# A change to a kernel

A Trainium2 kernel in Tile. Each change is traced through the code before it is run; then its result is given, and at the end why.

## The inputs

From the reference program:

~~~python
D_MODEL = 1024
BATCH = 1
SEQ = 512
DEPTH = 2
DEC_BATCH = 8
DEC_SEQ = 1
PAST_LEN = 4096
PAGE_SIZE = 128
N_AB = (DEPTH + 1) // 2
N_C = DEPTH // 2
D_S5 = D_MODEL // 2
S5_GROUP = 16
S5_GROUPS = D_S5 // S5_GROUP
S5_STATE = 64
D_HG = D_MODEL // 2
HG_DK = 128
HG_HEADS = D_HG // HG_DK
HG_DV = D_HG // HG_HEADS
HG_CHUNK = 16
D_AB_IN = D_S5 + 4 * D_HG
D_CONF = D_MODEL
CONF_W = 31
N_MEM = 256
X_HEADS = 4
X_HEAD_DIM = D_MODEL // X_HEADS
D_FF = ((8 * D_MODEL // 3 + 127) // 128) * 128
FFN_W = 3
EPS = 1e-6
N_NORMS = 7
NG_MIX_PRE, NG_MIX_POST, NG_X_PRE, NG_X_POST, NG_FFN_PRE, NG_FFN_POST, NG_MEM = range(N_NORMS)
kernel_name = 'hybrid_s5_hgrn2_conformer_decoder_step'
~~~

The reference program's inputs, by name, type and shape:

~~~text
x_prompt: float32 [1, 512, 1024]
x_sample: float32 [8, 1, 1024]
cache_mem_k: float32 [2, 8, 256, 4, 256]
cache_mem_v: float32 [2, 8, 256, 4, 256]
state_s5_re: float32 [1, 8, 32, 64]
state_s5_im: float32 [1, 8, 32, 64]
state_hgrn: float32 [1, 8, 4, 128, 128]
state_conf: float32 [1, 8, 30, 1024]
state_ffn: float32 [2, 8, 2, 2816]
mem_prompt: float32 [1, 256, 1024]
norm_gains: float32 [2, 7, 1024]
w_ab_in: float32 [1, 1024, 2560]
w_ab_out: float32 [1, 1024, 1024]
s5_lambda_re: float32 [1, 32, 64]
s5_lambda_im: float32 [1, 32, 64]
s5_b_re: float32 [1, 32, 64, 16]
s5_b_im: float32 [1, 32, 64, 16]
s5_c_re: float32 [1, 32, 16, 64]
s5_c_im: float32 [1, 32, 16, 64]
s5_d: float32 [1, 512]
s5_log_dt: float32 [1, 32]
s5_w_glu: float32 [1, 512, 512]
s5_b_glu: float32 [1, 512]
hg_lb_logits: float32 [1, 512]
hg_gnorm: float32 [1, 512]
w_conf_in: float32 [1, 1024, 2048]
conf_dw: float32 [1, 31, 1024]
conf_dw_b: float32 [1, 1024]
conf_ln_g: float32 [1, 1024]
conf_ln_b: float32 [1, 1024]
w_conf_out: float32 [1, 1024, 1024]
w_xq: float32 [2, 1024, 1024]
w_xk: float32 [2, 1024, 1024]
w_xv: float32 [2, 1024, 1024]
w_xo: float32 [2, 1024, 1024]
w_ffn_in: float32 [2, 1024, 5632]
ffn_dw: float32 [2, 3, 2816]
ffn_dw_b: float32 [2, 2816]
w_ffn_out: float32 [2, 2816, 1024]
~~~

## The kernel

This version passes the check below. Parts that the changes do not touch are left out, as marked.

~~~python
import math
from contextlib import ExitStack
import numpy as np
import concourse.bass as bass
import concourse.tile as tile
from concourse import mybir
F32 = mybir.dt.float32
F32R = mybir.dt.float32r
I32 = mybir.dt.int32
AF = mybir.ActivationFunctionType
ALU = mybir.AluOpType
AX = mybir.AxisListType
PSUM = bass.MemoryType.PSUM
DRAM = bass.MemoryType.DRAM
P = 128
D = 1024
KC = D // P
LP = 512
NB = 8
NT = LP + NB
HALVES = ((256, 0, 256), (512, 256, 264))
HMAX = 264
TAIL = 3
FTAIL = 5
VP = (4, 1, 1)
RQ = (0,)
RF = ()
RC = ()
CUT0 = (2, 1)
CUTC = (2, 1)
CUTQ = (0, 1)
CUTF = (2, 1)
GW = ()
HGRN = (('t', 0), ('L', (0, 1, 2, 3)), 0, ('L', (0, 1, 2, 3)), ('s', 0), ('t', 1), ('q', 0), 1, ('L', (0, 1, 2, 3)), ('s', 1), 2, ('q', 1), ('L', (0, 1, 2, 3)), ('t', 2), ('s', 2), ('q', 2), ('L', (0, 1, 2, 3)), ('L', (0, 1, 2, 3)), ('M',), ('o', 0), ('t', 3), ('L', (0, 1, 2, 3)), ('s', 3), ('q', 3), ('K', 0), 3, ('V', 0), ('K', 1), ('K', 2), ('V', 1), ('o', 2), ('N', 0), ('N', 1), 4, ('K', 3), ('V', 2), 5, ('V', 3), ('N', 2), ('N', 3), ('R',))
MEMN = (-1, -1, -1, -1)
MEMG = ((0, 1, 2, 3), ())
CPAIR = (1, 3)
NE = "VG"
LG = ((0, 0, 0), (0, 0, 0), (0, 1, 1))
POOL_TAPS = {1: 31, 4: 31, 6: 15}
CSTEP = 13
FILL = (4, 1, 6, 3)
NSOP = 7
START = (0, (0, 2, 0), 1, (2, 2, 0), (4, 4, 0), 2, (0, 4, 1), (4, 4, 1))
CVP = (0, 1, 0, 1, 0, 1, 0, 1, 0, 1, 0, 1, 0, 0, 0, 1)
SAFTER = ((), (), (), (0, 1), (2, 3), (4,), (5,), (6,))
ATT = 'p0 p1 s7 t0 m0 p2 t1 b0 b1 v0 b2 b3 p3 t2 b4 b5 t3 b6 b7 f0 v1'
DIRECT1 = 4
POOL_X = (3, 6, 7)
NPART = 6
DEPTH = 2
NM = 256
XH = 4
NFF = 22
QUARTERS = ((0, 6), (6, 12), (12, 17), (17, 22))
CW = 31
EPS = 1e-6
NG = 32
TS5 = 8
NK5 = LP // TS5
U5 = NK5 + 2 * NB
H5 = NK5 + NB
HH = 4
G_MIX_PRE, G_MIX_POST, G_X_PRE, G_X_POST, G_FFN_PRE, G_FFN_POST, G_MEM = range(7)
_col = [0]
def _cols(n):
    a = _col[0]
    _col[0] += n
    return a
PC_G = _cols(DEPTH * 7 * KC)
PC_D = _cols(4)
PC_BG = _cols(4)
PC_LB = _cols(4)
PC_GN = _cols(4)
PC_CW = _cols(CW * KC)
PC_CB = _cols(KC)
PC_LG = _cols(KC)
PC_LNB = _cols(KC)
PC_FW = _cols(DEPTH * 3 * NFF)
PC_FB = _cols(DEPTH * NFF)
NPAR = _col[0]
_col[0] = 0
S_LR, S_LI, S_DT = _cols(16), _cols(16), _cols(16)
S_BR, S_BI, S_CR, S_CI = _cols(256), _cols(256), _cols(256), _cols(256)
S_H0 = _cols(256)
NS5P = _col[0]
NCONST = 256 + 128 + 8 + 1 + 8 + 8 + 1
NSLAB = 21
def trunk(ctx, tc, I, O, dbg=None):
    nc = tc.nc
    V, A, G, T = nc.vector, nc.scalar, nc.gpsimd, nc.tensor
    const = ctx.enter_context(tc.tile_pool(name="const", bufs=1))
    xres = ctx.enter_context(tc.tile_pool(name="xres", bufs=1))
    slabs = ctx.enter_context(tc.tile_pool(name="slabs", bufs=NSLAB))
    wpool = ctx.enter_context(tc.tile_pool(name="wpool", bufs=3))
    small = ctx.enter_context(tc.tile_pool(name="small", bufs=4))
    psA = ctx.enter_context(tc.tile_pool(name="psA", bufs=3, space=PSUM))
    psB = ctx.enter_context(tc.tile_pool(name="psB", bufs=2, space=PSUM))
    def slab(name, dt=F32, n=NT):
        return slabs.tile([P, n], dt, tag="slab", name=name)
    def halves(t):
        return [t[:, c0:c0 + m] for _, c0, m in HALVES]
    def xslab(name, hv):
        return slabs.tile([P, HMAX], F32R, tag="xn", name=name, bufs=32)[:, :HALVES[hv][2]]
    def pa(name):
        return psA.tile([P, 1024], F32, tag="pa", name=name)
    def pb(name):
        return psB.tile([P, 512], F32, tag="pb", name=name)
    def act(out, in_, f, **kw):
        return A.activation(out, in_, f, **kw)
    def preload(f, src):
        t = small.tile([P, 1], F32, tag="tab", name="tab", bufs=1)
        act(t, src[:, 0:1], f, scale=0.0, bias=eps)
    def tt(e, out, a, b, op):
        e.tensor_tensor(out, a, b, op=op)
    def stt(out, in0, s, in1, op0, op1):
        V.scalar_tensor_tensor(out, in0, s, in1, op0=op0, op1=op1)
    def ts(e, out, in0, s1, s2, op0, op1=None):
        if op1 is None:
            e.tensor_scalar(out, in0, s1, None, op0=op0)
        else:
            e.tensor_scalar(out, in0, s1, s2, op0=op0, op1=op1)
    MUL, ADD, SUB = ALU.mult, ALU.add, ALU.subtract
    def f32(t):
        return t.bitcast(F32)
    par = const.tile([P, NPAR], F32, name="par")
    cst = const.tile([P, NCONST], F32, name="cst")
    ident = cst[:, 0:128]
    ident_pad = cst[:, 0:256]
    ones = cst[:, 256:384]
    bmask = cst[:, 384:392]
    eps = cst[:, 392:393]
    tmask = cst[:, 393:401]
    qmask = cst[:, 401:409]
    sign = cst[:, 409:410]
    xt = xres.tile([P, KC, NT], F32, name="x")
    x = [xt[:, c] for c in range(KC)]
    def gain(l, kind, c):
        a = PC_G + (l * 7 + kind) * KC + c
        return par[:, a:a + 1]
    def pcol(base, c):
        return par[:, base + c:base + c + 1]
    def raw_w(src, nk=KC, n=P):
        raw = wpool.tile([P, nk, n], F32, tag="wraw", name="wraw", bufs=3)
        nc.sync.dma_start(raw, src)
        return raw
    def load_w(src, lo_eng=None, nk=KC, n=P, pool=None):
        raw = wpool.tile([P, nk, n], F32, tag="wraw", name="wraw", bufs=3)
        nc.sync.dma_start(raw, src)
        hi, lo = [], []
        step = nk if pool else (nk + 1) // 2
        for k0 in range(0, nk, step):
            m = min(step, nk - k0)
            if pool:
                h, w = (pool.tile([P, m, n], F32R, tag=t, name=t, bufs=FTAIL) for t in ("twh", "twl"))
            else:
                h = wpool.tile([P, m, n], F32R, tag="whi", name="whi", bufs=6)
                w = wpool.tile([P, m, n], F32R, tag="wlo", name="wlo", bufs=6)
            act(h, raw[:, k0:k0 + m], AF.Copy)
            tt(lo_eng or V, w, raw[:, k0:k0 + m], f32(h), SUB)
            hi += [h[:, k] for k in range(m)]
            lo += [w[:, k] for k in range(m)]
        return hi, lo
    def mm(ps, w, acts, hvs=(0, 1), last=True, first=True):
        wh, wl = w
        n = len(acts)
        for k, (hi, lo) in enumerate(acts):
            for i, (a, b) in enumerate(((wh, hi), (wh, lo), (wl, hi))):
                for hv in hvs:
                    o, _, m = HALVES[hv]
                    T.matmul(ps[:, o:o + m], a[k], b[hv],
                             start=first and k == 0 and i == 0,
                             stop=last and k == n - 1 and i == 2)
        return ps[:, 256:256 + NT]
    def project_first(acts, ws, raw=(), nrm=None, cut=0):
        pss = [pa("pf") for _ in ws]
        if nrm is not None:
            nrm.gather()
        for part in (slice(0, 2), slice(2, None)):
            for hv in range(2):
                for k in range(len(acts)):
                    for ps, w in list(zip(pss, ws))[part]:
                        mm(ps, (w[0][k:k + 1], w[1][k:k + 1]), acts[k:k + 1], (hv,),
                           first=k == 0, last=k == len(acts) - 1)
                if nrm is not None and (part.start or 0, hv) == cut:
                    nrm.finish()
        out = [ps[:, 256:256 + NT] for ps in pss]
        for i in raw:
            t = slab("raw")
            act(t, out[i], AF.Copy)
            out[i] = t
        return out
    def column_sums(accs, hv, issued=None):
        m = HALVES[hv][2]
        b = pb("pcs")
        for i, a in enumerate(accs):
            ins = T.matmul(b[:, :m], ones, a, start=i == 0, stop=i == len(accs) - 1)
        if issued is not None:
            issued.append(ins.ins if hasattr(ins, "ins") else ins)
        return b[:, :m]
    def rstd(accs, n, hv, y, s_, issued=None):
        y, s_ = halves(y)[hv], halves(s_)[hv]
        rstd_of(column_sums(accs, hv, issued), n, y, s_)
    def rstd_of(ps, n, y, s_):
        act(y, ps, AF.Abs_reciprocal_sqrt, scale=1.0 / n, bias=eps)
        act(s_, y, AF.Square, scale=math.sqrt(0.5 / n))
        stt(s_, ps, n * EPS, s_, ADD, MUL)
        V.scalar_tensor_tensor(y, s_, 1.5, y, op0=SUB, op1=MUL, reverse0=True)
    class Sum:
        def __init__(self, n, engines=(G,), direct=1):
            self.n, self.engines, self.direct = n, engines, direct
            self.i, self.accs = [0, 0], [{}, {}]
        def add(self, sq, hvs=(0, 1)):
            i = self.i[hvs[0]]
            e = i if i >= self.n - self.direct else self.engines[i % len(self.engines)]
            for hv in hvs:
                self.i[hv] += 1
            if len(hvs) == 1 and self.direct and hvs[0] and i >= self.n - DIRECT1:
                self.accs[1][i] = sq
            elif e not in self.accs[hvs[0]]:
                for hv in hvs:
                    self.accs[hv][e] = sq
            elif len(hvs) == 2:
                tt(e, self.accs[0][e], self.accs[0][e], sq, ADD)
            else:
                a = halves(self.accs[hvs[0]][e])[hvs[0]]
                tt(V if self.direct else e, a, a, halves(sq)[hvs[0]], ADD)
        def parts(self, hv):
            return [halves(a)[hv] for a in self.accs[hv].values()]
    def half_split(src, g, name, hv, lo_eng=None):
        hi, lo = xslab(name + "h", hv), xslab(name + "l", hv)
        if g is None:
            act(hi, src, AF.Copy)
            tt(lo_eng or V, lo, src, f32(hi), SUB)
        else:
            act(hi, src, AF.Copy, scale=g)
            stt(lo, src, g, f32(hi), MUL, SUB)
        return hi, lo
    def split(src, g, name, lo_eng=None):
        a, b = [half_split(halves(src)[hv], g, name, hv, lo_eng) for hv in range(2)]
        return [a[0], b[0]], [a[1], b[1]]
    class Norm:
        def __init__(self, l, kind):
            self.l, self.kind = l, kind
            self.xs = [([None, None], [None, None]) for _ in range(KC)]
            self.sum = Sum(KC, tuple({'V': V, 'G': G}[c] for c in NE), 0)
            self.sq = [None] * KC
        def piece(self, c, hv):
            hi, lo = half_split(halves(x[c])[hv], gain(self.l, self.kind, c), "xn", hv)
            self.xs[c][0][hv], self.xs[c][1][hv] = hi, lo
        def squares(self, c, hv):
            if self.sq[c] is None:
                self.sq[c] = slab("sq")
            act(halves(self.sq[c])[hv], halves(x[c])[hv], AF.Square)
            self.sum.add(self.sq[c], (hv,))
        def gather(self):
            for hv in range(2):
                for c in range(KC):
                    self.squares(c, hv)
        def finish(self):
            self.r, s_ = slab("rstd"), slab("rs")
            for hv in range(2):
                rstd(self.sum.parts(hv), D, hv, self.r, s_)
# ... lines 264 to 267 left out
        def load(n):
            if n in part:
                return load_w(w_of(n)[:, 4:8], nk=4)
            return load_w(w_of(n))
        def evac(n, ps, sq, y, sl):
            if n in part:
                tt(V, y[:, sl], y[:, sl], ps[:, sl], ADD)
                act(sq[:, sl], y[:, sl], AF.Square)
            else:
                act(y[:, sl], ps[:, sl], AF.Copy)
                act(sq[:, sl], ps[:, sl], AF.Square)
        def inputs(n):
            return acts[4:8] if n in part else acts
# ... lines 281 to 302 left out
    class Boundary:
        def __init__(self, gains, l=None, kind=None, loads=()):
            self.nrm = None if l is None else Norm(l, kind)
            self.loads, self.gains = loads, gains
            self.rp = self.rs = None
        def half(self, hv, ys, s):
# ... lines 309 to 319 left out
            def ordered(f, *args):
                with tc.issue_after(last[0]) if last[0] is not None else ExitStack():
                    i = f(*args)
                last[0] = i.ins if hasattr(i, "ins") else i
            def scaled(c):
                ordered(V.scalar_tensor_tensor, ys[c][:, cs], ys[c][:, cs], self.gains[c], r, MUL, MUL)
            def added(c):
                ordered(lambda: V.tensor_tensor(x[c][:, cs], x[c][:, cs], ys[c][:, cs], op=ADD))
                self.follow(c, hv, cs)
# ... lines 329 to 332 left out
            for c in range(KC):
                if c in POOL_X:
                    continue
                scaled(c)
                if ahead is not None:
                    added(ahead)
                ahead = c
# ... lines 340 to 342 left out
        def follow(self, c, hv, cs):
            if self.nrm is not None:
                self.nrm.piece(c, hv)
            else:
                nc.sync.dma_start(O["yT"][:, c, cs], x[c][:, cs])
    def mixer0(nxt):
        nc.sync.dma_start(par[:, :PC_D], I["par"][:, :PC_D])
        wu = []
        def load_x(c, n, hv):
            _, c0, m = HALVES[hv]
            nc.sync.dma_start(xt[:, c:c + n, c0:c0 + m], I["xT"][:, c:c + n, c0:c0 + m])
# ... lines 354 to 362 left out
        for hv in range(2):
            for c in range(KC):
                nrm.piece(c, hv)
        def perm(ap):
            return ap.rearrange("p (s k) -> p k s", s=TS5)
        def nat(ap):
            return ap.rearrange("p (k s) -> p k s", s=TS5)
        ya = [None] * 4
        yb = [None] * 4
        with ExitStack() as es:
            s5 = es.enter_context(tc.tile_pool(name="s5", bufs=1))
            dram = es.enter_context(tc.tile_pool(name="s5d", bufs=1, space=DRAM))
            us = []
            ud = dram.tile([512, LP], F32, name="ud")
            uds = dram.tile([512, NB], F32, name="uds")
            yd = dram.tile([512, LP], F32, name="yd")
            yds = dram.tile([512, NB], F32, name="yds")
            kd = dram.tile([2, 16, 16, 256], F32, name="kd")
            def in_u(ps):
                u = slab("u")
                tt(V, perm(u[:, :LP])[:, 0:32, :], nat(ps[:, 0:256]), nat(r[:, 0:256]), MUL)
                tt(V, perm(u[:, :LP])[:, 32:64, :], nat(ps[:, 256:512]), nat(r[:, 256:512]), MUL)
                tt(V, u[:, LP:], ps[:, 512:520], r[:, LP:], MUL)
                f0 = len(us) * P
                nc.sync.dma_start(ud[f0:f0 + P, :], u[:, :LP])
                nc.sync.dma_start(uds[f0:f0 + P, :], u[:, LP:])
                us.append(u)
            sp = s5.tile([P, NS5P], F32, name="sp")
            nc.sync.dma_start(sp, I["s5p"])
            PW = s5.tile([P, 2, 9, 16], F32, name="PW")
            PA = s5.tile([P, 2, 9, 16], F32, name="PA")
            PR = s5.tile([P, 2, 16, 8], F32, name="PR")
            PO = s5.tile([P, 2, 16, 8], F32, name="PO")
            Ut = s5.tile([P, NG, U5], F32, name="U")
            BB = s5.tile([P, 2, 16, 16], F32, name="BB")
            pt_ = [s5.tile([P, 16], F32, name=f"pt{i}") for i in range(8)]
            cm1 = s5.tile([P, 4, 16], F32, name="cm1")
            cm2 = s5.tile([P, 4, 16], F32, name="cm2")
            def cmul(e, o_r, o_i, a_r, a_i, b_r, b_i, t1, t2):
                tt(e, t1, a_r, b_r, MUL)
                tt(e, t2, a_i, b_i, MUL)
                tt(e, o_r, t1, t2, SUB)
                tt(e, t1, a_r, b_i, MUL)
                tt(e, t2, a_i, b_r, MUL)
                tt(e, o_i, t1, t2, ADD)
            def powers(W):
                for n in (1, 2, 4):
                    bc = [W[:, i, n, :][:, None, :].to_broadcast([P, n, 16]) for i in range(2)]
                    cmul(V, W[:, 0, n + 1:2 * n + 1, :], W[:, 1, n + 1:2 * n + 1, :],
                         W[:, 0, 1:n + 1, :], W[:, 1, 1:n + 1, :], bc[0], bc[1],
                         cm1[:, :n, :], cm2[:, :n, :])
            ei_ = s5.tile([P, 16], I32, name="expi")
# ... lines 415 to 427 left out
            def s5_powers():
# ... lines 429 to 472 left out
                def v(o):
                    return sp[:, o:o + 256].rearrange("p (j c) -> p j c", c=16)
                b1 = s5.tile([P, 16, 16], F32, tag="sop", name="b1", bufs=NSOP)
                b2 = s5.tile([P, 16, 16], F32, tag="sop", name="b2", bufs=NSOP)
# ... lines 477 to 485 left out
            def sop(shape, name):
                return s5.tile(shape, F32, tag="sop", name=name, bufs=NSOP)
# ... lines 488 to 491 left out
            def s5_ops(hf):
                js = slice(hf * 8, hf * 8 + 8)
                X = [sop([P, 8, 16, 8], f"X{i}") for i in range(2)]
# ... lines 495 to 504 left out
                M = [sop([P, 8, P], f"M{i}") for i in range(2)]
# ... lines 506 to 518 left out
                KT = s5.tile([P, 256], F32, tag="KT", name="KT", bufs=1)
# ... lines 520 to 523 left out
            def s5_zero():
                z = slab("kz")
                G.memset(z[:112, :256], 0.0)
                for hf in range(2):
                    nc.sync.dma_start(kd[hf, :, 8:15, :], z[:112, :256])
            def s5_toeplitz(hf):
                for q in range(4):
                    raw = slab("kts")[:, :512]
                    k0 = kd[hf]
                    G.dma_start(raw, bass.AP(k0.tensor, k0.offset + q * 512, [[4096, 16], [256, 8], [1, 512]]))
                    act(TPt[hf][:, :, :, q * 2:q * 2 + 2], raw.rearrange("p (t g c) -> p g c t", t=2, c=16), AF.Copy)
            def s5_E(hf):
# ... lines 536 to 539 left out
                E = [sop(full, f"E{i}") for i in range(2)]
# ... lines 541 to 549 left out
            def s5_u(hf):
                gs = slice(hf * 16, hf * 16 + 16)
                rows = slice(hf * 256, hf * 256 + 256)
                nc.sync.dma_start(Ut[:, gs, NB:NB + NK5],
                                  ud[rows].rearrange("(g c) (s k) -> (c s) g k", c=16, s=TS5))
                samp = uds[rows].rearrange("(g c) b -> c g b", c=16)
                nc.sync.dma_start(Ut[7:P:8, gs, 0:NB], samp)
                nc.sync.dma_start(Ut[0:P:8, gs, NB + NK5:U5], samp)
                for g in range(16):
                    Us[hf, g] = Ut[:, hf * 16 + g]
            W = s5.tile([P, 2, 8, 128], F32, name="W")
            Ws = s5.tile([P, 2, 16, NB], F32, name="Ws")
# ... lines 562 to 581 left out
            def s5_scan():
# ... lines 583 to 587 left out
                nai = s5.tile([P, 16], F32, name="nai")
                ts(V, nai, a8i, -1.0, None, MUL)
                t1 = s5.tile([P, 2, 16, 8], F32, name="t1")
                t2 = s5.tile([P, 2, 16, 8], F32, name="t2")
# ... lines 592 to 598 left out
                B = s5.tile([P, 2, 9, 16], F32, name="Bs")
# ... lines 600 to 602 left out
                nbi = s5.tile([P, 16], F32, name="nbi")
# ... lines 604 to 631 left out
            def s5_state(t1, t2):
                h0 = sp[:, S_H0:S_H0 + 256].rearrange("p (i j b) -> p i j b", i=2, b=NB)
                a1 = [PW[:, i, 1, :][:, :, None].to_broadcast([P, 16, 8]) for i in range(2)]
                sh = s5.tile([P, 2, 16, NB], F32, name="shs")
                cmul(V, sh[:, 0], sh[:, 1], h0[:, 0], h0[:, 1], a1[0], a1[1], t1[:, 0], t1[:, 1])
                tt(V, sh, sh, Ws, ADD)
                nc.sync.dma_start(O["s_s5"], sh)
            def s5_emit(hf, Hs, E, other):
                Y = sop([P, 16, H5], "Y")
# ... lines 641 to 663 left out
            def s5_out(c):
                y = sop([P, NT], "y5")
                u = us[c]
                nc.sync.dma_start(y[:, :LP], yd[c * P:(c + 1) * P, :])
                nc.sync.dma_start(y[:, LP:], yds[c * P:(c + 1) * P, :])
                us_, ys_ = (v[:, :LP].rearrange("p (s k) -> p s k", s=TS5) for v in (u, y))
                stt(us_, us_, pcol(PC_D, c), ys_[:, ::-1, :], MUL, ADD)
                stt(u[:, LP:], u[:, LP:], pcol(PC_D, c), y[:, LP:], MUL, ADD)
                act(u, u, AF.Gelu_apprx_tanh)
                zs.append(u)
            zsp = []
            def s5_split(z):
                t = s5.tile([P, 2, NT], F32R, tag="sop", name="zsp", bufs=NSOP)
                act(t[:, 0], z, AF.Copy)
                tt(V, t[:, 1], z, f32(t[:, 0]), SUB)
                zsp.append((halves(t[:, 0]), halves(t[:, 1])))
# ... lines 680 to 696 left out
            lbt = const.tile([P, 4, 4], F32, name="lbt")
            def lower_bound():
                lg = par[:, PC_LB:PC_LB + 4]
                m_, e_, lb, om = (lbt[:, i] for i in range(4))
                ts(V, m_, lg, 1.0, None, MUL)
                tt(V, e_, lg, m_, SUB)
                act(e_, e_, AF.Exp)
                V.reciprocal(m_, e_)
                tt(V, e_, e_, m_, MUL)
                tt(V, lb, e_, e_, SUB)
                ts(V, om, lb, -1.0, 1.0, MUL, ADD)
            hz = {}
            def block(h, i):
                for _ in steps(h, i):
                    pass
# ... lines 712 to 728 left out
            def fill(n):
                for _ in range(n):
                    block(*todo.pop(0))
# ... lines 732 to 745 left out
            M = []
# ... lines 747 to 751 left out
            E = [s5_E(hf) for hf in range(2)]
# ... lines 753 to 768 left out
        with ExitStack() as es:
            hg = es.enter_context(tc.tile_pool(name="hg", bufs=1))
            mk = hg.tile([P, 4, P], I32, name="mk")
            nc.sync.dma_start(mk, I["hmask"])
            def hslab(name):
                return hg.tile([P, LP], F32, tag="hsl", name=name, bufs=14)
            def ch(c):
                return slice(c * P, (c + 1) * P)
            def v4(t):
                return t.rearrange("p (c n) -> p c n", c=4)
            S0, k, vt, Q, att, F, S, ft = {}, {}, {}, {}, {}, {}, {}, {}
            def prepare(h):
                q, f, v, og = (hz[h][i] for i in range(4))
                S0[h] = hg.tile([P, NB, P], F32, tag="S0", name="S0", bufs=2)
                nc.sync.dma_start(S0[h], I["hgS"][:, h])
                k[h] = hg.tile([P, NT], F32, tag="hk", name="hk", bufs=4)
# ... lines 785 to 794 left out
                ft[h] = hg.tile([P, 512], F32, tag="F", name="F", bufs=4)
# ... lines 796 to 798 left out
            def scores(h, ps, qq):
                for c in range(4):
                    T.matmul(ps[:, ch(c)], k[h][:, ch(c)], qq[:, ch(c)], start=True, stop=True)
            sv = {}
            def s_turn(h):
                q, f, v, og = (hz[h][i] for i in range(4))
                pst = pb("pst")
                T.transpose(pst[0:NB, 0:P], v[:, LP:NT], ident)
                T.transpose(pst[0:NB, P:2 * P], k[h][:, LP:NT], ident)
                vs = hg.tile([NB, 2, P], F32, tag="vs", name="vs", bufs=2)
                act(vs.rearrange("b i n -> b (i n)"), pst[0:NB, 0:2 * P], AF.Copy)
                vd = hg.tile([NB, NB, P], F32, tag="vd", name="vd", bufs=1)
                for b in range(NB):
                    act(vd[:, b], vs[:, 0], AF.Copy, scale=bmask[0:NB, b:b + 1])
                sv[h] = vs, vd
            def s_state(h):
                f, (vs, vd) = hz[h][1], sv[h]
                pv = pa("pvs")
                for j in range(2):
                    T.matmul(pv[:, j * 512:j * 512 + 512], vs[:, 1], vd[:, 4 * j:4 * j + 4, :],
                             start=True, stop=True)
                for b in range(NB):
                    stt(S0[h][:, b, :], S0[h][:, b, :], f[:, LP + b:LP + b + 1], pv[:, b * P:(b + 1) * P],
                        MUL, ADD)
                nc.sync.dma_start(O["s_hgrn"][:, h], S0[h])
            def s_query(h):
# ... lines 825 to 832 left out
                m = hg.tile([64, NB, P], F32, tag="vd", name="qd", bufs=1)
                tt(V, m, sv["pq"][0:64].rearrange("p (b n) -> p b n", b=NB),
                   qmask[0:64, :, None].to_broadcast([64, NB, P]), MUL)
                os_ = hg.tile([64, P], F32, tag="vs", name="os", bufs=2)
                V.tensor_reduce(os_, m.rearrange("p b n -> p n b"), axis=AX.X, op=ADD)
                sv["os"] = os_
            def s_out(h):
                pst = pb("pst")
                T.transpose(pst[:, 0:64], sv["os"], ident[0:64, 0:64])
                for i in range(2):
                    act(hz[h + i][0][:, LP:], pst[:, 32 * i + 24:32 * i + 32], AF.Copy)
# ... lines 844 to 880 left out
            def state(h):
# ... lines 882 to 889 left out
                S = hslab("hS")
# ... lines 891 to 895 left out
            def values(h):
                S = St[h]
# ... lines 898 to 908 left out
            def normed(h):
                o, sq = hz[h][0], St[h]
                rp, rs = slab("rstd"), slab("rs")
                ps = pa("pcs")
                for hv in range(2):
                    oo, _, m = HALVES[hv]
                    T.matmul(ps[:, oo:oo + m], ones, halves(sq)[hv], start=True, stop=True)
                rstd_of(ps[:, 256:256 + NT], P, rp, rs)
                tt(V, o, o, rp, MUL)
                yb[h] = split(o, None, "yb")
            part = {}
            def partial(n):
                ps = mm(pa("pp"), load_w(I["w_ab_out"][n, :, 0:4], nk=4), ya)
                part[n] = hg.tile([P, NT], F32, tag="part", name="part", bufs=NPART)
                act(part[n], ps, AF.Copy)
# ... lines 924 to 950 left out
    def mixer1(bd, nxt, kvp, hs, mem):
        nrm, xs = bd.nrm, bd.nrm.xs
        l = 1
        with ExitStack() as es:
            cf = es.enter_context(tc.tile_pool(name="cf", bufs=1))
            cw = par[:, PC_CW:PC_CW + CW * KC].rearrange("p (c j) -> p c j", j=CW)
            us, cs = [], [None] * KC
            def gate(n, pg, pu):
                tt(V, pg, pg, r, MUL)
                act(pg, pg, AF.Sigmoid)
                u = slab("cu")
                tt(V, u, pu, r, MUL)
                tt(V, u, u, pg, MUL)
                nc.sync.dma_start(O["p_conf"][:, n, :], u[:, LP - (CW - 1):LP])
                nc.sync.dma_start(O["s_conf"][:, n, CW - 2, :], u[:, LP:])
                us.append(u)
            def tap(n, d):
                return cw[:, n, CW - 1 - d:CW - d]
            def conv(n):
                u, np_ = us[n], POOL_TAPS.get(n, 0)
                c = cs[n] = cf.tile([P, NT], F32, tag="cc", name="cc", bufs=KC)
# ... lines 972 to 980 left out
                for d in range(cut + 1, CW):
                    t = cf.tile([P, LP], F32, tag="ct", name="ct", bufs=3)
# ... lines 983 to 990 left out
                        yield
                    if np_:
                        stt(pc[:, 1:], u[:, 0:LP - 1], tap(n, 1), pc[:, 1:], MUL, ADD)
                        tt(V, c[:, :LP], c[:, :LP], pc, ADD)
                    else:
                        stt(c[:, 1:LP], u[:, 0:LP - 1], tap(n, 1), pc[:, 1:], MUL, ADD)
                        act(c[:, 0:1], pc[:, 0:1], AF.Copy)
                    yield
            def chain(ns):
                for n in ns:
                    yield from conv(n)
            wl = lambda n: load_w(I["w_conf_in"][n], G)
            p0 = project_first(xs, bd.ws, RC, nrm, CUTC)
            r = nrm.r
            gate(0, *p0[:2])
            dve = chain(n for n in range(KC) if POOL_TAPS.get(n, 0) < CW)
            for n in range(1, KC):
                for _ in range(CSTEP):
                    next(dve)
                pg = p0[2] if n == 1 else mm(pa("pcg"), wl(KC + n), xs)
                pu = mm(pa("pca"), wl(n), xs)
                gate(n, pg, pu)
                if POOL_TAPS.get(n, 0) == CW:
                    for _ in conv(n):
                        pass
            for _ in dve:
                pass
            kmem = memory_k(1, mem, kvp)
            m = halves(slab("cmu"))
            rp, rs = slab("rstd"), slab("rs")
            sqs = [slab("csq") for _ in range(KC)]
            vals = []
            vp = memory_v(1, mem, kvp, vals)
            last = []
            def v_part():
                with tc.issue_after(last[-1]) if last else ExitStack():
                    next(vp)
            for _ in range(VP[0]):
                v_part()
            for hv in range(2):
                ps = column_sums([halves(c)[hv] for c in cs], hv, last)
                act(m[hv], ps, AF.Copy, scale=1.0 / D)
                for n in range(KC):
                    c = halves(cs[n])[hv]
                    tt(V, c, c, m[hv], SUB)
                    act(halves(sqs[n])[hv], c, AF.Square)
                    if n in CPAIR:
                        a = halves(sqs[n - 1])[hv]
                        tt(G, a, a, halves(sqs[n])[hv], ADD)
            for hv in range(2):
                for _ in range(VP[1 + hv]):
                    v_part()
                rstd([halves(q)[hv] for n, q in enumerate(sqs) if n not in CPAIR], D, hv, rp, rs, last)
            for _ in range(8 - sum(VP)):
                v_part()
            acts = [([None] * 2, [None] * 2) for _ in range(KC)]
            for hv in range(2):
                for n in range(KC):
                    c = halves(cs[n])[hv]
                    tt(V, c, c, halves(rp)[hv], MUL)
                    act(c, c, AF.Silu, scale=pcol(PC_LG, n), bias=pcol(PC_LNB, n))
                    acts[n][0][hv], acts[n][1][hv] = half_split(c, None, "cz", hv)
            kv = kmem, vals
            ps = project_first(acts, [load_w(I["w_conf_out"][n]) for n in range(3)])
            out_proj(lambda n: I["w_conf_out"][n], acts, l, G_MIX_POST, nxt, first=ps)
        return kv
    mrs = []
    def mem_load(i):
        mt = slab("mt", n=512)
        nc.sync.dma_start(mt.rearrange("p (c n) -> p c n", c=2), I["memT"][:, 2 * i:2 * i + 2, :])
        return mt
    def mem_norm():
        mts = [mem_load(i) for i in range(4)]
        acc = slab("macc", n=512)
        act(acc, mts[0], AF.Square)
        for mt in mts[1:]:
            sq = slab("msq", n=512)
            act(sq, mt, AF.Square)
            tt(G, acc, acc, sq, ADD)
        tt(V, acc[:, :NM], acc[:, :NM], acc[:, NM:], ADD)
        return mts, acc
    def mem_rstd(acc):
        pm = pb("pms")
        T.matmul(pm[:, :NM], ones, acc[:, :NM], start=True, stop=True)
        y, s_ = slab("mr", n=NM), slab("ms", n=NM)
        act(y, pm[:, :NM], AF.Abs_reciprocal_sqrt, scale=1.0 / D, bias=eps)
        act(s_, y, AF.Square, scale=math.sqrt(0.5 / D))
        stt(s_, pm[:, :NM], D * EPS, s_, ADD, MUL)
        ms = const.tile([P, NM], F32, name="mrs")
        V.scalar_tensor_tensor(ms, s_, 1.5, y, op0=SUB, op1=MUL, reverse0=True)
        mrs.append(ms)
    def mem_piece(l, i, mt, out, pool=None):
        c = 2 * i
        m2 = mt.rearrange("p (c n) -> p c n", c=2)
        tt(G if i in MEMG[l] else V, m2, m2, mrs[0][:, None, :].to_broadcast([P, 2, NM]), MUL)
        if l == 1:
            m = pool.tile([P, 2 * NM], F32, tag=f"mem{i}", name="mem").rearrange("p (j n) -> p j n", j=2)
            for j in range(2):
                act(m[:, j], m2[:, j], AF.Copy, scale=gain(l, G_MEM, c + j))
                out.append(m[:, j])
            return
        mh, ml = slab("mh", F32R, 512), slab("ml", F32R, 512)
        for j in range(2):
            ci = slice(j * NM, (j + 1) * NM)
            act(mh[:, ci], mt[:, ci], AF.Copy, scale=gain(l, G_MEM, c + j))
            stt(ml[:, ci], mt[:, ci], gain(l, G_MEM, c + j), f32(mh[:, ci]), MUL, SUB)
            out.append((mh[:, ci], ml[:, ci]))
    def mem_split(l, pool):
        out = []
        for i in range(4):
            mem_piece(l, i, mem_load(i), out, pool)
        return out
    def memory_k(l, m, kvp):
        Kh, Kl = (kvp.tile([P, KC, NM], F32R, tag=t, name=t) for t in ("Kh", "Kl"))
        step = 4 if l == 1 else 2
        for n0 in range(0, KC, step):
            ps = pa("pkk") if l == 1 else pb("pkk")
            for n in range(n0, n0 + step):
                o = ps[:, (n - n0) * NM:(n - n0 + 1) * NM]
                if l == 1:
                    w = raw_w(I["w_xk"][l, n])
                    for k in range(KC):
                        T.matmul(o, w[:, k], m[k], start=k == 0, stop=k == KC - 1)
                else:
                    wh, wl = load_w(I["w_xk"][l, n])
                    for k, (mh, ml) in enumerate(m):
                        for i, (a, b) in enumerate(((wh, mh), (wh, ml), (wl, mh))):
                            T.matmul(o, a[k], b, start=k == 0 and i == 0, stop=k == KC - 1 and i == 2)
                if n % 2 == 0:
                    continue
                kf = slab("kf", n=2 * NM)
                ks = slice(n - 1, n + 1)
                kv = kf.rearrange("p (n m) -> p n m", n=2)
                act(kf, ps[:, (n - 1 - n0) * NM:(n + 1 - n0) * NM], AF.Copy)
                act(Kh[:, ks], kv, AF.Copy)
                tt(V, Kl[:, ks], kv, f32(Kh[:, ks]), SUB)
                nc.sync.dma_start(O["mem_k"][l, :, ks, :], kv)
        return Kh, Kl
    def memory_v(l, m, kvp, out):
        out += [kvp.tile([P, 2, D], F32R, tag=t, name=t) for t in ("Vh", "Vl")]
        Vh, Vl = out
        for nh in range(2):
            ps = pa("pvv")
            for kp in range(4):
                src = I["w_xv"][l, nh, kp]
                ws = raw_w(src, nk=2, n=512) if l == 1 else load_w(src, nk=2, n=512)
                for k2 in range(2):
                    k = kp * 2 + k2
                    for mt_ in range(2):
                        ms = slice(mt_ * P, mt_ * P + P)
                        o = ps[:, mt_ * 512:mt_ * 512 + 512]
                        if l == 1:
                            T.matmul(o, m[k][:, ms], ws[:, k2], start=k == 0, stop=k == KC - 1)
                            continue
                        (mh, ml), (wh, wl) = m[k], ws
                        for i, (a, b) in enumerate(((mh, wh), (ml, wh), (mh, wl))):
                            T.matmul(o, a[:, ms], b[k2], start=k == 0 and i == 0, stop=k == KC - 1 and i == 2)
                if kp < 3:
                    yield
            for mt_ in range(2):
                vf = slab("vf", n=512)
                cs_ = slice(nh * 512, nh * 512 + 512)
                act(vf, ps[:, mt_ * 512:mt_ * 512 + 512], AF.Copy)
                act(Vh[:, mt_, cs_], vf, AF.Copy)
                tt(V, Vl[:, mt_, cs_], vf, f32(Vh[:, mt_, cs_]), SUB)
                nc.sync.dma_start(O["mem_v"][l, mt_, :, cs_], vf)
            yield
    def attention(bd, l, kv, ap, nxt, spare=None):
        nrm, xs = bd.nrm, bd.nrm.xs
        (Kh, Kl), (Vh, Vl) = kv
        qs = []
        pss = []
        def own(i):
            return (spare or ap).tile([P, 2 * NM], F32, tag=f"mem{i}", name=f"own{i}")
        qms = [t[:, j * NM:(j + 1) * NM] for t in (own(0), own(1)) for j in range(2)]
        qt = ap.tile([P, KC, NB], F32, name="qt")
        for qm in qms:
            G.memset(qm, 0.0)
        def query(n, ps):
            q = slab("q")
            tt(V, q, ps, r, MUL)
            qh, ql = slab("qh", F32R), slab("ql", F32R)
            act(qh, q, AF.Copy)
            tt(V, ql, q, f32(qh), SUB)
            qs.append((qh, ql))
            if n == KC - 3:
                preload(AF.Exp, q)
            G.tensor_copy(qt[:, n], q[:, LP:])
        def s_scores(n):
            h = n // 2
            qm = qms[h]
            G.tensor_copy(qm[:, h:h + 97:32], qt[:, n, 0:4])
            G.tensor_copy(qm[:, 132 + h:229 + h:32], qt[:, n, 4:])
            if n == 0:
                pss.append(pb("pss"))
            for bq in range(2):
                ck = ap.tile([P, 4, NM], F32, tag="ck", name="ck", bufs=2)
                nc.sync.dma_start(ck, I["cK"][l, n, bq])
                for i in range(4):
                    b = bq * 4 + i
                    T.matmul(pss[0][32 * i:32 * i + 32, :NM], qm[:, b * 32:b * 32 + 32], ck[:, i, :],
                             start=n == 0 and bq == 0, stop=n == KC - 1 and bq == 1, tile_position=(0, 32 * i))
        def s_softmax():
            ps = pss[0][:, :NM]
            st = small.tile([P, 4], F32, tag="sst", name="sst")
            V.tensor_reduce(st[:, 0:1], ps, axis=AX.X, op=ALU.max)
            ts(V, st[:, 1:2], st[:, 0:1], -1.0 / 16, None, MUL)
            p = ap.tile([P, NM], F32, tag="sp", name="sp")
            act(p, ps, AF.Exp, scale=1.0 / 16, bias=st[:, 1:2], accum_out=st[:, 2:3])
            V.reciprocal(st[:, 3:4], st[:, 2:3])
            ts(V, p, p, st[:, 3:4], None, MUL)
            pt = pb("pspt")
            for mt_ in range(2):
                T.transpose(pt[:, mt_ * P:mt_ * P + P], p[:, mt_ * P:mt_ * P + P], ident)
            pms = []
            for bq in range(2):
                pms.append([])
                for mt_ in range(2):
                    if bq:
                        pm = slab("pm", n=XH * P)
                    else:
                        pm = own(2 + mt_)
                    pm = pm.rearrange("p (h n) -> p h n", h=XH)
                    G.memset(pm, 0.0)
                    src = pt[:, mt_ * P:mt_ * P + P].rearrange("p (i n) -> p n i", n=32)
                    V.tensor_copy(pm[:, :, bq * 4:bq * 4 + 100:33], src[:, bq * 4:bq * 4 + 4, :])
                    pms[bq].append(pm)
            return pms
        def s_values(b, pms, pso):
            for mt_ in range(2):
                if CVP[2 * b + mt_]:
                    cv = ap.tile([P, D], F32, tag="ck", name="cv", bufs=2)
                else:
                    cv = wpool.tile([P, D], F32, tag="wraw", name="cv", bufs=3)
                nc.sync.dma_start(cv, I["cV"][l, b, mt_ * P:mt_ * P + P, :])
                for h in range(XH):
                    T.matmul(pso[32 * h:32 * h + 32, :NM], pms[b // 4][mt_][:, h, b % 4 * 32:b % 4 * 32 + 32],
                             cv[:, h * NM:(h + 1) * NM], start=b == 0 and mt_ == 0, stop=b == NB - 1 and mt_ == 1,
                             tile_position=(0, 32 * h))
        def s_finish(pso):
            o = ap.tile([P, NM], F32, tag="sp", name="so")
            act(o, pso[:, :NM], AF.Copy)
            pt = pb("psot")
            for dc in range(2):
                T.transpose(pt[:, dc * P:dc * P + P], o[:, dc * P:dc * P + P], ident)
            for h in range(XH):
                for dc in range(2):
                    src = pt[:, dc * P + 32 * h:dc * P + 32 * h + NB]
                    hi, lo = (t[2 * h + dc][1][:, 256:] for t in (oh, ol))
                    act(hi, src, AF.Copy)
                    tt(V, lo, src, f32(hi), SUB)
        def p_scores(lt):
            ls = slice(lt * P, lt * P + P)
            ps = pa("psc")
            for h in range(XH):
                for dc in range(2):
                    qh, ql = qs[2 * h + dc]
                    for i, (a, b) in enumerate(((qh, Kh), (ql, Kh), (qh, Kl))):
                        T.matmul(ps[:, h * NM:(h + 1) * NM], a[:, ls], b[:, 2 * h + dc, :],
                                 start=dc == 0 and i == 0, stop=dc == 1 and i == 2)
            st = small.tile([P, 16], F32, tag="pst", name="pst")
            V.tensor_reduce(st[:, 0:4], ps.rearrange("p (h m) -> p h m", h=XH), axis=AX.X, op=ALU.max)
            ts(V, st[:, 4:8], st[:, 0:4], -1.0 / 16, None, MUL)
            p = ap.tile([P, XH, NM], F32, tag="pp", name="pp", bufs=2)
            for h in range(XH):
                act(p[:, h], ps[:, h * NM:(h + 1) * NM], AF.Exp, scale=1.0 / 16, bias=st[:, 4 + h:5 + h],
                    accum_out=st[:, 8 + h:9 + h])
            V.reciprocal(st[:, 12:16], st[:, 8:12])
            tt(V, p, p, st[:, 12:16, None].to_broadcast([P, XH, NM]), MUL)
            return p
        def p_turn(p, PTh, PTl, half):
            pt = pa("ppt")
            for h in range(XH):
                for mt_ in range(2):
                    o = (h * 2 + mt_) * P
                    T.transpose(pt[:, o:o + P], p[:, h, mt_ * P:mt_ * P + P], ident)
            dst = slice(half * P, half * P + P)
            pv = pt.rearrange("p (a n) -> p a n", n=P)
            act(PTh[:, :, dst], pv, AF.Copy)
            tt(V, PTl[:, :, dst], pv, f32(PTh[:, :, dst]), SUB)
        def p_values(pair, PTh, PTl):
            for hp in range(2):
                ps = pa("pvo")
                for h2 in range(2):
                    h = hp * 2 + h2
                    for dc in range(2):
                        cs_ = slice(h * NM + dc * P, h * NM + dc * P + P)
                        o = (h2 * 2 + dc) * 256
                        for mt_ in range(2):
                            for i, (a, b) in enumerate(((Vh, PTh), (Vl, PTh), (Vh, PTl))):
                                T.matmul(ps[:, o:o + 256], a[:, mt_, cs_], b[:, 2 * h + mt_, :],
                                         start=mt_ == 0 and i == 0, stop=mt_ == 1 and i == 2)
                for q in range(4):
                    c = hp * 4 + q
                    hi, lo = oh[c][pair][:, :256], ol[c][pair][:, :256]
                    act(hi, ps[:, q * 256:q * 256 + 256], AF.Copy)
                    tt(V, lo, ps[:, q * 256:q * 256 + 256], f32(hi), SUB)
        wq = lambda n: load_w(I["w_xq"][l, n])
        p0 = project_first(xs, bd.ws or [wq(n) for n in range(3)], RQ, nrm, CUTQ)
        r = nrm.r
        for n in range(KC):
            query(n, p0[n] if n < len(p0) else mm(pa("pq"), wq(n), xs))
            for m in SAFTER[n]:
                s_scores(m)
        oh = [[xslab("oh", hv) for hv in range(2)] for _ in range(KC)]
        ol = [[xslab("ol", hv) for hv in range(2)] for _ in range(KC)]
        PT = [[ap.tile([P, 8, 256], F32R, tag=f"PT{i}", name=f"PT{i}") for i in range(2)] for _ in range(2)]
        ps_, pms, pso = {}, [], []
        for kind, i in ((z[0], int(z[1])) for z in ATT.split()):
            if kind == "p":
                ps_[i] = p_scores(i)
            elif kind == "s":
                s_scores(i)
            elif kind == "m":
                pms += s_softmax()
            elif kind == "t":
                p_turn(ps_[i], *PT[i // 2], i % 2)
            elif kind == "v":
                p_values(i, *PT[i])
            elif kind == "b":
                if i == 0:
                    pso.append(pb("pso"))
                s_values(i, pms, pso[0])
            else:
                s_finish(pso[0])
        out_proj(lambda n: I["w_xo"][l, n], list(zip(oh, ol)), l, G_X_POST, nxt)
    def conv_history(pool, hs):
        cw = par[:, PC_CW:PC_CW + CW * KC].rearrange("p (c j) -> p c j", j=CW)
        for c in (slice(0, 4), slice(4, 8)):
            hist = pool.tile([P, 4, CW - 1, NB], F32, tag="chist", name="chist")
            nc.sync.dma_start(hist, I["stc"][:, c])
            nc.sync.dma_start(O["s_conf"][:, c, 0:CW - 2, :], hist[:, :, 1:, :])
            tt(G, hist, hist, cw[:, c, 0:CW - 1, None].to_broadcast([P, 4, CW - 1, NB]), MUL)
            V.tensor_reduce(hs[:, c], hist.rearrange("p c j b -> p c b j"), axis=AX.X, op=ADD)
    def ffn(bd, l, groups, extra, nxt, also=None):
        nrm, xs = bd.nrm, bd.nrm.xs
        with ExitStack() as es:
            fp = es.enter_context(tc.tile_pool(name="ffn", bufs=1))
            st = fp.tile([P, 2, NFF, NB], F32, name="fst")
            nc.sync.dma_start(st, I["stf"][:, l])
            nc.sync.dma_start(O["s_ffn0"][:, l], st[:, 1])
            hist = fp.tile([P, NFF, NB], F32, name="fhist")
            h2 = fp.tile([P, NFF, NB], F32, name="fh2")
            fw = par[:, PC_FW + l * 66:PC_FW + (l + 1) * 66].rearrange("p (j f) -> p j f", j=3)
            def hist_ops():
                tt(G, hist, st[:, 0], fw[:, 0, :, None].to_broadcast([P, NFF, NB]), MUL)
                tt(G, h2, st[:, 1], fw[:, 1, :, None].to_broadcast([P, NFF, NB]), MUL)
                tt(G, hist, hist, h2, ADD)
            ftail = fp.tile([P, NFF, 10], F32, name="ftail")
            ys = [None] * KC
            s = Sum(KC)
            wi = lambda f: load_w(I["w_ffn_in"][l, f], G)
            def branch(f, pa_, pb_):
                a = slab("fa")
                tt(V, a, pa_, r, MUL)
                G.tensor_copy(ftail[:, f, :], a[:, LP - 2:])
                c = slab("fc")
                act(c, a, AF.Identity, scale=fw[:, 2, f:f + 1], bias=pcol(PC_FB + l * NFF, f))
                stt(c[:, 1:LP], a[:, 0:LP - 1], fw[:, 1, f:f + 1], c[:, 1:LP], MUL, ADD)
                stt(c[:, 2:LP], a[:, 0:LP - 2], fw[:, 0, f:f + 1], c[:, 2:LP], MUL, ADD)
                tt(V, c[:, LP:], c[:, LP:], hist[:, f, :], ADD)
                act(c, c, AF.Gelu_apprx_tanh)
                tt(G, c, c, r, MUL)
                tt(V, c, c, pb_() if callable(pb_) else pb_, MUL)
                hi = fp.tile([P, NT], F32R, tag="h", name="hhi", bufs=extra)
                lo = fp.tile([P, NT], F32R, tag="h", name="hlo", bufs=extra)
                act(hi, c, AF.Copy)
                tt(V, lo, c, f32(hi), SUB)
                return halves(hi), halves(lo)
            for ti, (f0, f1) in enumerate(groups):
                hs = []
                for f in range(f0, f1):
                    if f == 0:
                        p0 = project_first(xs, bd.ws, RF, nrm, CUTF)
                        r = nrm.r
                        hist_ops()
                        hs.append(branch(0, *p0[:2]))
                    else:
                        pa_ = p0[2] if f == 1 else mm(pa("pfa"), wi(f), xs)
                        pb_ = mm(pa("pfb"), wi(NFF + f), xs)
                        hs.append(branch(f, pa_, pb_))
                load = lambda n, p=None: load_w(I["w_ffn_out"][l, n, :, f0:f1, :], nk=f1 - f0, pool=p)
                if ti < len(groups) - 1:
                    for n in range(KC):
                        ps = mm(pa("pfo"), load(n), hs)
                        if ti == 0:
                            ys[n] = slab("fy")
                            act(ys[n], ps, AF.Copy)
                        else:
                            tt(V, ys[n], ys[n], ps, ADD)
                    if ti == 0 and also is not None:
                        also(fp)
                    continue
                def evac(n, ps, sq, y, sl):
                    tt(V, y[:, sl], y[:, sl], ps[:, sl], ADD)
                    act(sq[:, sl], y[:, sl], AF.Square)
                for n in range(KC - FTAIL):
                    sq = slab("sqy")
                    evac(n, mm(pa("pfo"), load(n), hs), sq, ys[n], slice(0, NT))
                    s.add(sq)
                tail(range(KC - FTAIL, KC), ys, s, lambda n: load(n, fp),
                     lambda n: hs, evac, nxt)
            nc.sync.dma_start(O["ffn_t"][:, l], ftail)
    def q_loads(l):
        return [lambda n=n: load_w(I["w_xq"][l, n], G if LG[1][n] else V) for n in range(3)]
    def ffn_loads(l):
        return [lambda n=n, e=e: load_w(I["w_ffn_in"][l, n], G if e else V) for n, e in zip((0, NFF, 1), LG[2])]
    def gains(l, kind):
        return [gain(l, kind, n) for n in range(KC)]
    b1 = Boundary(gains(0, G_MIX_POST), 0, G_X_PRE)
    mem = mixer0(b1)
    b2 = Boundary(gains(0, G_X_POST), 0, G_FFN_PRE, ffn_loads(0))
    with tc.tile_pool(name="kv0", bufs=1) as kvp, tc.tile_pool(name="attn0", bufs=1) as ap:
        kv = memory_k(0, mem, kvp), []
        for _ in memory_v(0, mem, kvp, kv[1]):
            pass
        attention(b1, 0, kv, ap, b2)
    b3 = Boundary(gains(0, G_FFN_POST), 1, G_MIX_PRE, [lambda n=n, e=e: load_w(I["w_conf_in"][n], G if e else V) for n, e in zip((KC, 0, KC + 1), LG[0])])
    with tc.tile_pool(name="chs", bufs=1) as hp:
        chs = hp.tile([P, KC, NB], F32, name="chs")
        mem = []
        def ahead(pool):
            conv_history(pool, chs)
            mem.extend(mem_split(1, hp))
        ffn(b2, 0, QUARTERS, 15, b3, ahead)
        b4 = Boundary(gains(1, G_MIX_POST), 1, G_X_PRE, q_loads(1))
        b5 = Boundary(gains(1, G_X_POST), 1, G_FFN_PRE, ffn_loads(1))
        with tc.tile_pool(name="kv1", bufs=1) as kvp:
            kv = mixer1(b3, b4, kvp, chs, mem)
            with tc.tile_pool(name="attn1", bufs=1) as ap:
                attention(b4, 1, kv, ap, b5, hp)
    ffn(b5, 1, QUARTERS, 15, Boundary(gains(1, G_FFN_POST)))
def _blocks(w):
    k, n = w.shape
    return np.ascontiguousarray(w.reshape(k // P, P, n // P, P).transpose(2, 1, 0, 3))
def _pack(a):
    return a.reshape(-1, P).T
# ... lines 1428 to 1439 left out
    def gp(a):
        return a.reshape((16, P) + a.shape[2:])
    lr, li = gp(f["s5_lambda_re"][0]).T, gp(f["s5_lambda_im"][0]).T
    ldt = gp(np.broadcast_to(f["s5_log_dt"][0][:, None], (NG, 64))).T
    def bp(a):
        return gp(a).transpose(1, 0, 2).reshape(P, 256)
    cr, ci = f["s5_c_re"][0].transpose(0, 2, 1), f["s5_c_im"][0].transpose(0, 2, 1)
    def hp(a):
        return gp(a.transpose(1, 2, 0)).transpose(1, 0, 2).reshape(P, P)
# ... lines 1449 to 1481 left out
_OUTS = {
# ... lines 1483 to 1487 left out
def _build(nc, arrays, dbg=None):
    I = {k: nc.dram_tensor(k, v.shape, mybir.dt.from_np(v.dtype), kind="ExternalInput").ap()
         for k, v in arrays.items()}
    O = {k: nc.dram_tensor("o_" + k, s, F32, kind="ExternalOutput").ap() for k, s in _OUTS.items()}
    with tile.TileContext(nc, schedule_with_timeline_sim=True) as tc, ExitStack() as ctx:
        trunk(ctx, tc, I, O, dbg)
# ... lines 1494 to 1510 left out
def kernel(**inputs):
    import concourse.bacc as bacc
    from concourse.bass_utils import run_bass_kernel_spmd
    nc = bacc.Bacc("TRN2", target_bir_lowering=False, num_devices=1)
    arrays = _inputs(inputs)
    _build(nc, arrays)
    r = run_bass_kernel_spmd(nc, [arrays], core_ids=[0])
    return _results({k: r.results[0]["o_" + k] for k in _OUTS})
~~~

## The check

Each version is built for the chip and then run in the instruction-level simulator with its race detector on. The run must end, and the outputs must be finite and agree with the reference within bounds. A version can fail by a data race, a semaphore race, a deadlock, NaN or inf, wrong values, a read of memory that it has not written, or a refusal by the build. The simulator fills memory that was never written with NaN and refuses most reads of bytes that still belong to an earlier tile. Tile gives a tile its slot at its first write; tiles of one tag take their slots in the order in which the code first writes them, while other ready work may be reordered; a deadlock over slots is found when the kernel is built. The race detector takes semaphore waits and drains, with what follows from them, as order. Queue order serves between TensorE's matmuls and transposes, except in the row-tile case below; on another engine it does not order a compute instruction's write after an earlier compute instruction's read, whatever the distance. It also counts as data races, when nothing orders them, two engines on one PSUM bank and 32-partition quadrant, reads included; two matmuls from different row tiles of one tiling mode into one bank and quadrant; and two Pool instructions in which different Q7 cores both read or both write the same 16 partitions, the cores being counted from each operand's start partition. A wait on an engine's compute instruction covers its earlier compute instructions. Most reads of SBUF or PSUM bytes last written under another tensor's name are refused, padding included.

## Change 1, to the kernel above

~~~diff
--- before.py
+++ after.py
@@ -1184,7 +1184,7 @@
             if n == 0:
                 pss.append(pb("pss"))
             for bq in range(2):
-                ck = ap.tile([P, 4, NM], F32, tag="ck", name="ck", bufs=2)
+                ck = ap.tile([P, 4, NM], F32, tag="ck", name="ck", bufs=4)
                 nc.sync.dma_start(ck, I["cK"][l, n, bq])
                 for i in range(4):
                     b = bq * 4 + i
@@ -1219,7 +1219,7 @@
         def s_values(b, pms, pso):
             for mt_ in range(2):
                 if CVP[2 * b + mt_]:
-                    cv = ap.tile([P, D], F32, tag="ck", name="cv", bufs=2)
+                    cv = ap.tile([P, D], F32, tag="ck", name="cv", bufs=4)
                 else:
                     cv = wpool.tile([P, D], F32, tag="wraw", name="cv", bufs=3)
                 nc.sync.dma_start(cv, I["cV"][l, b, mt_ * P:mt_ * P + P, :])
~~~

### Trace

1. Hunk 1 sets `bufs=4` instead of 2 on `ck` in `s_scores`: pool `ap`, tag "ck", tile [128, 4, 256] F32. Hunk 2 sets the same count on `cv` in `s_values`: same pool and tag, tile [128, 1024] F32. No index, DMA, matmul or PSUM tile is altered.

2. Size of the tag: 4·256·4 = 4096 B per partition and 1024·4 = 4096 B, so the slot size stays 4096 B. Two slots were 8192 B and four are 16384 B, a growth of 8192 B in both attention phases. Both sites of the tag now name the same count, so they do not disagree.

3. Rotation by hand. With `SAFTER` and `s7`, `s_scores` runs for n = 0..7 with bq = 0, 1, giving 16 `ck` tiles. Tiles 0..3 take four slots, tile 4 waits for the matmuls of tile 0, tile 9 for tile 5, and tile 15 for tile 11. `CVP` has seven ones, so seven `cv` tiles follow as tiles 16..22, tile 16 waiting for tile 12. Each DMA fills its whole tile before `T.matmul(... ck[:, i, :] ...)` or the `cv` matmuls read it. Could more slots form a cycle? A reuse now waits for an older tile than before, whose readers come earlier in the code. That adds no wait toward later work, so the question closes on ordering.

4. Does it fit? The Trainium skill gives 224 KiB active per partition, with about 208 KiB usable after the 16 KiB DMA-descriptor scratch: 212992 B. A sum is formed for the pools open during attention 0.

5. Pools that stay open:
- `par`: 112 + 16 + 248 + 24 + 132 + 44 = 576 columns, 2304 B.
- `cst`: 410 columns, 1640 B. `lbt`: 64 B. `mrs`: 1024 B. These four make 5032 B.
- `small`: `pst` 4·64 = 256 B, `sst` 4·16 = 64 B, `tab` 4 B, so 324 B before padding.
- `xres`: 8·520·4 = 16640 B.
- `slabs`: 21·2080 = 43680 B, plus "xn" 32·264·4 = 33792 B, together 77472 B.
- `wpool`: "wraw" 3·4096 = 12288 B, "whi" 6·2048 = 12288 B, "wlo" 12288 B, together 36864 B.

Sum: 5032 + 324 + 16640 + 77472 + 36864 = 136332 B.

6. `kv0`: `Kh`, `Kl` at 8·256·4 = 8192 B each and `Vh`, `Vl` at 2·1024·4 = 8192 B each, 32768 B. Running sum: 169100 B.

7. `attn0` before the change: `spare` is None, so `own(0)`..`own(3)` lie in `ap`, 4·2048 = 8192 B; `qt` 256 B; "ck" 8192 B; "sp" 1024 B; "pp" 2·4096 = 8192 B; "PT0" and "PT1" 8·256·4 = 8192 B each, 16384 B. Together 42240 B. Total before: 211340 B, which leaves 1652 B under 212992 B, so the passing code fits.

8. After the change `attn0` holds 50432 B and the total is 219532 B. That exceeds 212992 B by 6540 B, before padding. Could something be counted twice? `mixer0` opens its `s5` and `hg` pools in `ExitStack` blocks that close before attention, and neither is in the sum. The pools summed are nested around `attention(b1, 0, kv, ap, b2)`: `const`, `xres`, `slabs`, `wpool` and `small` through `ctx`, and `kv0` and `attn0` through the `with` line. Every tag in the sum has at least one printed tile of the size used, and left-out lines can only add bytes.

9. Attention 1: `chs` 256 B and mem0..mem3 8192 B in `hp`, `kv1` 32768 B, and `attn1` without the own tiles 34048 B before, 42240 B after. Totals: 211596 B before, 219788 B after, over by 6796 B. The `cf` pool has closed inside `mixer1` by then.

10. Is the limit perhaps the full 224 KiB (229376 B)? Only then would 219532 B fit. Cross-check with the printed FFN tiles: 1408 + 704 + 704 + 880 + 15·2080 + 3840 + tail weights 2·5·2560 = 64336 B, with `hp` 8448 B and the 136332 B: 209116 B. The printed `hg` tiles give 2048 + 28672 + 8192 + 8320 + 8192 + 2048 + 4096 + 12480 = 74048 B, total 210380 B. These phases also stop just below 212992 B, which agrees with the stated usable size. `G.dma_start(raw, ...)` is a DMA from the Pool queue, whose descriptor rings use that carveout.

11. Weighing: ordering, initialisation and PSUM use show no fault. The space overflow is certain from printed tiles given the 208 KiB budget, and it is met at build time, first in `attn0`. The forecast is a refusal of the build for lack of SBUF space; the remaining doubt is the exact usable limit.

Verdict before the run: the build refuses it (chance of passing: 4 in 100).

### Result

The version was refused by the build.

~~~text
ValueError: Not enough space for pool "attn0" with 49.25 kb per partition, max_allocated=0 in MemoryType.SB. There was 42.59375 kb per partition left
  Pool allocated at kernel.py:1403
  line 1516, in kernel: _build(nc, arrays)
  line 1492, in _build: with tile.TileContext(nc, schedule_with_timeline_sim=True) as tc, ExitStack() as ctx:
~~~

## Trying a fix

Step 8 found it: its 50432 B are the message's 49.25 kb for "attn0", against 42.59375 kb left. Step 9's attn1 overflows likewise. A repair must free the added 8192 B in both; tag "pp", two slots of 4096 B like "ck", can share the four.

~~~diff
--- before.py
+++ after.py
@@ -1252,5 +1252,5 @@
             V.tensor_reduce(st[:, 0:4], ps.rearrange("p (h m) -> p h m", h=XH), axis=AX.X, op=ALU.max)
             ts(V, st[:, 4:8], st[:, 0:4], -1.0 / 16, None, MUL)
-            p = ap.tile([P, XH, NM], F32, tag="pp", name="pp", bufs=2)
+            p = ap.tile([P, XH, NM], F32, tag="ck", name="pp", bufs=4)
             for h in range(XH):
                 act(p[:, h], ps[:, h * NM:(h + 1) * NM], AF.Exp, scale=1.0 / 16, bias=st[:, 4 + h:5 + h],
~~~

Both attention pools return to their earlier sizes, 41.25 kb in `attn0`, and the DMA tiles keep four slots to draw on. The new risk is a slot cycle: a `cv` tile may wait for the softmax tile of `p2`, freed by `t2` later in the code. Those transposes need no `cv` and no later "ck" tile, and three "pa" slots leave them room, so a deadlock looks unlikely. Every shared tile is fully written before its reads. Chance of passing: 86 in 100.

The patched version passed the check.

The run confirms that both attention pools fit and that the shared slots form no deadlock; the patched version was not run on a chip. The patch cures the fault and keeps `bufs=4`, but gives up the two slots reserved for `pp`, which now compete with `ck` and `cv`. "A repair must free the added 8192 B in both" is too much: `attn0` had 1376 B to spare, so 6816 B would do there.

## Why change 1 failed

The deciding rule, from the message, is that a pool must fit into what the open pools leave. The roughly 208 KiB usable per partition is in the Trainium skill. With two "ck" slots `attn0` needed 42240 B of the 43616 B left, and that margin of 1376 B protected the passing kernel.

On a chip. The build refuses this version, so no program exists and nothing reaches a chip.

The trace in hindsight. The forecast was right, and steps 7 and 8 decided it.

Step 7 is false in "which leaves 1652 B": by the message 43616 − 42240 = 1376 B were left. The 276 B gap also makes the overflow 6816 B where step 8, "before padding", has 6540 B. Which tiles account for the gap is not shown.

The doubt about the usable limit in steps 10 and 11 is settled for this build: 224 KiB would have held the pool. The ordering argument of step 3 was not run for four slots used by `ck` and `cv` alone; in the patched version `pp` shares them, and that mix passed. Step 9's overflow in `attn1` was not reached; there too the patched version brings the pool back to its earlier size, and it passed.

To carry over. When `bufs` of a tag rises, add up in bytes its pool and every pool open together with it, padding included, and compare the sum with the usable SBUF per partition; here two more 4096 B slots exceeded a margin of 1376 B. Tiles of equal size may instead share the slots of one tag, once the order of their first writes and last uses has been checked for a cycle of waits.
